# A change to a kernel

A Trainium2 kernel in raw Bass. Each change is traced through the code before it is run; then its result is given, and at the end why.

## The inputs

From the reference program:

~~~python
D_MODEL = 1024
BATCH = 1
SEQ = 512
DEPTH = 2
GRID_W = 64
CTX_LEN = 256
FOUR_GROUPS = 4
FOUR_GC = D_MODEL // 8
FOUR_WIDTH = FOUR_GROUPS * FOUR_GC
NA_HEADS = 8
NA_HEAD_DIM = D_MODEL // 16
NA_WIDTH = NA_HEADS * NA_HEAD_DIM
NA_WIN_ROWS = 8
NA_WIN_COLS = 16
POOL_SIZES = (2, 4, 8, 16)
POOL_GC = D_MODEL // len(POOL_SIZES)
MLP_HIDDEN = 4 * D_MODEL
N_MOD = 6
RMS_EPS = 1e-6
N_EVEN = (DEPTH + 1) // 2
N_ODD = DEPTH // 2
DEPTH_2 = 1
MEM_LEN = 256
HEAD_DIM = 64
NSA_HEADS = D_MODEL // 128
NSA_KV_HEADS = NSA_HEADS // 4
NSA_GROUP = NSA_HEADS // NSA_KV_HEADS
NSA_WIDTH = NSA_HEADS * HEAD_DIM
NSA_KV_WIDTH = NSA_KV_HEADS * HEAD_DIM
CMP_BLOCK = 32
CMP_STRIDE = 16
CMP_HIDDEN = 2 * HEAD_DIM
SLC_BLOCK = 64
N_SELECT = 8
WINDOW = 256
NSA_QBLOCK = SLC_BLOCK
GLA_HEADS = 4
GLA_DK = 64
GLA_DV = 128
GLA_KEY_WIDTH = GLA_HEADS * GLA_DK
GLA_VAL_WIDTH = GLA_HEADS * GLA_DV
GLA_GATE_RANK = 16
GLA_TAU = 16.0
GLA_CHUNK = 64
XATTN_HEADS = 4
XATTN_HEAD_DIM = 128
def setup_inputs(seed=0):
    out = dict(first_inputs(seed))
    for name, value in second_inputs(seed + 1).items():
        if name != "x":
            out[name + "_2"] = value
    return out
def setup_inputs(seed=0):
    import zlib
    import numpy as np
    out = dict(_drawn_inputs(seed))
    spreads = {}
    factors = {'norm1_g': 5.687,
     'q_norm_g': 8.0,
     'k_norm_g': 8.0,
     'rpb': 8.0,
     'ln_mix_g_2': 7.952,
     'nsa_gate_b_2': 8.0,
     'cmp_pos_k_2': 8.0,
     'cmp_w1_k_2': 6.755,
     'cmp_w2_k_2': 6.883,
     'cmp_pos_v_2': 7.015,
     'gla_b_alpha_2': 4.514,
     'gla_norm_g_2': 8.0,
     'ln_x_g_2': 8.0,
     'ln_mem_g_2': 8.0,
     'ln_ffn_g_2': 20.102,
     'conv_b_2': 26.399,
     'ln_final_g_2': 7.958}
    for name, (base, spread) in spreads.items():
        noise = np.random.default_rng([zlib.crc32(name.encode()), seed]).standard_normal(out[name].shape)
        drawn = base * np.exp(spread * noise) if base else spread * noise
        out[name] = __import__('jax').numpy.asarray(drawn.astype(out[name].dtype))
    for name, factor in factors.items():
        out[name] = (out[name] * factor).astype(out[name].dtype)
    return out
~~~

## The kernel

This version passes the check below. Parts that the changes do not touch are left out, as marked.

~~~python
from contextlib import ExitStack
import numpy as np
import concourse.bass as bass
from concourse import mybir
ALU = mybir.AluOpType
ACT = mybir.ActivationFunctionType
F32 = mybir.dt.float32
F32R = mybir.dt.float32r
I32 = mybir.dt.int32
X = mybir.AxisListType.X
P = 128
D = 1024
S = 512
L = 256
KT = D // P
TT = S // P
LT = L // P
# ... lines 18 to 20 left out
GRID = 64
# ... lines 22 to 36 left out
    at, where = 0, {}
# ... lines 38 to 42 left out
COL, NCOL = column_places()
def host_constants():
# ... lines 45 to 51 left out
    ident = np.eye(P, dtype=np.float32)
    halves = np.kron(np.eye(2), np.ones((HD, HD))).astype(np.float32)
    col = np.arange(GRID)
# ... lines 55 to 81 left out
        self.panels = []
# ... lines 83 to 102 left out
    def group(self, name, panels, tiles, by):
        last = self.order[-1] if self.order else None
        base = {"tile0": 0, "a": 0, "d": 0}
        if last:
            g = self.groups[last]
            base = {"tile0": g["tile0"] + g["tiles"], "a": g["a"], "d": g["d"]}
        prev = self.groups[self.order[-2]] if len(self.order) > 1 else {"a": 0, "d": 0}
        g = dict(base, panels=panels, tiles=tiles, by=by, bank0=4 * (len(self.order) % 2),
                 wait_a=prev["a"], wait_d=prev["d"], before=(base["a"], base["d"]))
        g[by] += tiles
        self.groups[name] = g
        self.order.append(name)
def build(nc, a, out, stop=99, dumps=None):
    plan = Plan()
    def kview(w):
        return w.rearrange("(k p) n -> p k n", p=P)
    def panels(w, c0, ncols=512, k=KT, k0=0):
# ... lines 120 to 124 left out
    plan.group("xv", panels(a["w_xkv_2"][0], 512), 2, "a")
    plan.group("f", panels(w_in, 0), 4, "a")
    plan.group("q", panels(w_in, 512), 4, "a")
    pk = panels(w_in, 1024)
    plan.group("k", pk, 4, "a")
    plan.group("kc", pk, 4, "a")
    pv = panels(w_in, 1536)
    plan.group("v", pv, 4, "a")
# ... lines 133 to 138 stand in the diff
            if c < 7:
# ... lines 140 to 145 stand in the diff
    plan.group("p1", pp, 4, "d")
    mlp_groups(1)
    w2 = a["w_in_2"][0]
    plan.group("qa", panels(w2, 0), 4, "a")
    plan.group("kv1", panels(w2, 512), 4, "a")
    plan.group("kv2", panels(w2, 1024, 280), 3, "a")
    plan.group("qkb", panels(w2, 1304), 4, "a")
    plan.group("vb", panels(w2, 1816), 4, "a")
# ... lines 154 to 162 left out
    plan.group("xq", panels(a["w_xq_2"][0], 0), 4, "a")
    for j in range(2):
        plan.group(f"xo{j}", panels(a["w_xo_2"][0], 512 * j, k=4), 4, "d")
    FC = [4, 4, 4, 4, 4, 2]
    for c, n in enumerate(FC):
        plan.group(f"fu{c}", panels(a["w_up_2"][0], 512 * c, P * n), n, "d")
        plan.group(f"fg{c}", panels(a["w_up_2"][0], FFN + 512 * c, P * n), n, "d")
        for j in range(2):
# ... lines 171 to 181 stand in the diff
    with ExitStack() as ctx:
        def at(name, shape, kb, dt=F32):
            t = nc.alloc_sbuf_tensor_at(name, shape, dt, offset=int(kb * 1024))
            if dumps is not None:
                dumps[name] = t
            return t
        def sem(name):
            return ctx.enter_context(nc.semaphore(name))
        B0 = 16.25
        h = at("h", [P, KT, S], B0)
        u_hi = at("u_hi", [P, KT, S], B0 + 16, F32R)
        u_lo = at("u_lo", [P, KT, S], B0 + 32, F32R)
# ... lines 194 to 200 left out
        rstd = at("rstd", [P, S], B0 + 118)
        tmp = at("tmp", [P, 2, S], B0 + 120)
        col = at("col", [P, NCOL], B0 + 124)
        ident = at("ident", [P, P], B0 + 125.25)
        ones = at("ones", [P, P], B0 + 125.75)
        halves = at("halves", [P, P], B0 + 126.25)
        modc = at("modc", [P, 2, 48, 2], B0 + 126.75)
        gcol = at("gcol", [P, 8, 8], B0 + 127.5)
        silu = at("silu", [P, KT, 2], B0 + 127.75)
        stats = at("stats", [P, 8, 32], B0 + 127.875)
        eps = at("eps", [P, 1], B0 + 128.875)
        X0 = B0 + 129
# ... lines 213 to 225 left out
        vc = at("vc", [P, LT, S], X0 + 28)
# ... lines 227 to 240 left out
        piece_acc = [[at(f"piece_acc{e}{i}", [P, S], B0 + 112 + 8 * e + 2 * i) for i in range(2)] for e in range(2)]
        piece_prod = [at(f"piece_prod{i}", [P, S], B0 + 116 + 2 * i) for i in range(2)]
# ... lines 243 to 248 stand in the diff
        qa_t = at("qa_t", [P, 4, S], X0)
        kcv_t = at("kcv_t", [P, 2, S], X0 + 8)
# ... lines 251 to 307 left out
        ps = ctx.enter_context(nc.psum_tensor("ps", [P, 8, S], F32))
# ... lines 309 to 317 left out
        mod_loaded = [sem(f"mod_loaded{i}") for i in range(2)]
        mod_added = sem("mod_added")
# ... lines 320 to 325 stand in the diff
        w_hi_ready, w_lo_ready = sem("w_hi_ready"), sem("w_lo_ready")
        w_early = sem("w_early")
        tile_done = sem("tile_done")
        free_a, free_d = sem("free_a"), sem("free_d")
# ... lines 330 to 332 left out
        n_ready = sem("n_ready")
        act_chain, dve_chain, pool_chain = sem("act_chain"), sem("dve_chain"), sem("pool_chain")
        hn_sum, hn_root = sem("hn_sum"), sem("hn_root")
        hn_sq, qk_ready = sem("hn_sq"), sem("qk_ready")
        four_loaded, cw_done, cw_ready = sem("four_loaded"), sem("cw_done"), sem("cw_ready")
        z_done, z_ready = sem("z_done"), sem("z_ready")
        four_done, four_hi, four_kept = sem("four_done"), sem("four_hi"), sem("four_kept")
# ... lines 340 to 346 left out
        cnt_loaded, pooled, pooled_hi, pooled_ready = [sem(f"pool_{x}") for x in ("cnt", "t", "hi", "ready")]
# ... lines 348 to 370 left out
        MEM, CTX, X1, X2, Y1, Y2, MIX, XAT, FF, FIN = range(10)
        ncols = {MEM: L, CTX: L}
        def gain(n, k):
            if n in (MEM, MIX, XAT, FF, FIN):
                c0 = COL[{MEM: "ln_mem", MIX: "ln_mix", XAT: "ln_x", FF: "ln_ffn", FIN: "ln_final"}[n]]
                return col[:, c0 + k:c0 + k + 1]
            return gcol[:, n, k:k + 1]
        def shift(n, k):
            l, t0, src = {CTX: (0, 0, 1), X1: (0, 0, 0), X2: (0, 24, 0), Y1: (1, 0, 0), Y2: (1, 24, 0)}[n]
            return modc[:, l, t0 + k, src:src + 1]
# ... lines 381 to 394 left out
        def after_panel(eng, n):
            kind, value = RELEASED[n]
            eng.wait_ge(tile_done if kind == "tile" else w_early, value)
        def after_groups(eng, name):
            fa, fd = group_end(name)
            if fa:
                eng.wait_ge(free_a, fa)
            if fd:
                eng.wait_ge(free_d, fd)
# ... lines 404 to 435 left out
        def residual_tile(eng, n, k):
            eng.wait_ge(free_d, G[MADE_BY[n][k // 4]]["d"] - 3 + k % 4)
        def computed(eng, name):
            eng.wait_ge(tile_done, G[name]["tile0"] + G[name]["tiles"])
        @block.sync
        def _(sp):
# ... lines 442 to 475 left out
            def load_mod(i):
# ... lines 477 to 479 left out
                sp.dma_start(mod_raw[i % 2][:, :].rearrange("p (k n) -> p k n", k=4),
                             mod_source(i // 2, 4 * (i % 2), 4)).then_inc(mod_loaded[i % 2], 16)
# ... lines 482 to 519 left out
            sp.wait_ge(four_kept, 4)
# ... lines 521 to 528 left out
            for hh in range(NH):
                for x in range(per_head * hh, per_head * (hh + 1)):
                    for e in range(2):
                        if x >= 2:
                            sp.wait_ge((mod_added, mod_scaled)[e], FIRST_K + 2 * (x - 1))
                        sp.dma_start(piece_raw[e][x % 2][:, :, :], mod_source(piece_part(e, x), 2 * (x % 4), 2))\
# ... lines 535 to 537 left out
                    load_bias(hh + 2)
            if stop <= 3:
# ... lines 540 to 549 stand in the diff
            for n in range(end + 2, second):
                load_panel(n)
            if stop <= 6:
                return
            for n in range(second, n1 + 1):
                load_panel(n)
                if n == G["kv1"]["panels"][0]:
                    sp.wait_ge(n_ready, 8 * (MIX + 1))
# ... lines 558 to 592 left out
        def _(pe):
            def norm_sum(n):
                t = ncols.get(n, S)
                for k in range(KT):
                    pe.wait_ge(sq_ready, 8 * n + k + 1)
                    nc.tensor.matmul(ps[:, SUM_BANK[n], 0:t], ones[:, :], sq[:, k % 2, 0:t], start=(k == 0),
                                     stop=(k == KT - 1)).then_inc(sq_used, 1)
            def gemm(name, products, ready=None):
                g = G[name]
                if g["wait_a"]:
                    pe.wait_ge(free_a, g["wait_a"])
                if g["wait_d"]:
                    pe.wait_ge(free_d, g["wait_d"])
                for i, n in enumerate(g["panels"]):
# ... lines 607 to 611 left out
                    for m in range(g["tiles"]):
# ... lines 613 to 621 left out
                        if i == len(g["panels"]) - 1:
                            ins.then_inc(tile_done, 1)
# ... lines 624 to 644 left out
            def when_normed(n):
                return lambda k: pe.wait_ge(n_ready, N_READY[n] + k + 1)
            def mod_columns(c):
# ... lines 648 to 660 left out
                ins.then_inc(mod_summed, 1)
# ... lines 662 to 700 left out
            gemm("kc", by_feature(uc, L))
            gemm("v", by_token(u))
# ... lines 703 to 715 stand in the diff
                    ins = nc.tensor.matmul(ps[:, g // 2, 256 * (g % 2) + P * x:256 * (g % 2) + P * x + P],
                                           dft_c[:, x, :], w_four[:, g, :], start=True, stop=True)
            ins.then_inc(cw_done, 1)
            pe.wait_ge(cw_ready, 1)
            for g in range(4):
                if g >= 1:
                    pe.wait_ge(z_ready, 2 * g)
                for m in range(TT):
                    ins = nc.tensor.matmul(ps[:, 2 + m // 2, 256 * (m % 2):256 * (m % 2) + 256],
# ... lines 725 to 730 stand in the diff
                for x in range(2):
                    for m in range(TT):
                        ins = nc.tensor.matmul(ps[:, 4 + g % 2, :], z[g % 2][:, m, P * x:P * x + P],
                                               dft[:, x, m, :], start=(x == 0 and m == 0), stop=(x == 1 and m == 3))
                ins.then_inc(four_done, 1)
            if stop <= 2:
                return
            pe.wait_ge(qk_ready, 10)
            pe.wait_ge(four_kept, 4)
# ... lines 740 to 784 left out
            def turn_out(o, n0):
                for j in range(4):
                    for i in range(TT):
                        ins = nc.tensor.transpose(ps[:, j, P * i:P * i + P], o[:, i, P * j:P * j + P], ident[:, :])
                    ins.then_inc(ot_turned, 1)
            pe.wait_ge(na_o, NUNIT)
            turn_out(o_na, 0)
            pe.wait_ge(mod_ready, 2)
# ... lines 793 to 798 stand in the diff
                pe.wait_ge(root_ready, n + 1)
                def when_hidden(c):
                    return lambda k: pe.wait_ge(a_ready, 32 * l + 4 * c + k + 1)
                gemm(f"m{l}a0", by_feature(u), when_normed(n))
                for c in range(8):
                    if c < 7:
                        gemm(f"m{l}a{c + 1}", by_feature(u))
# ... lines 806 to 817 stand in the diff
            pe.wait_ge(w_lo_ready, n + 1)
            for j in range(2):
                for m in range(4):
                    g = 2 * j + m // 2
                    c = slice(P * (m % 2), P * (m % 2) + P)
                    pe.wait_ge(pooled_ready, g + 1)
                    for kk in range(2):
                        todo = three_w(ps[:, G[f"p{j}"]["bank0"] + m, :], hi[:, 2 * g + kk, c], lo[:, 2 * g + kk, c],
# ... lines 826 to 828 left out
                    ins.then_inc(tile_done, 1)
# ... lines 830 to 893 left out
            def ns_turn(n):
# ... lines 895 to 903 left out
                nc.tensor.transpose(ps[0:NCMP, 5, 384:512], pr[:, 896:896 + NCMP], ident[:, :]).then_inc(ns_t, 1)
# ... lines 905 to 1057 left out
            pe.wait_ge(n_ready, N_READY[FIN] + 8)
# ... lines 1059 to 1068 left out
        def _(act):
            chain = [0]
            def link(ins):
                chain[0] += 1
                ins.then_inc(act_chain, 1)
                act.wait_ge(act_chain, chain[0])
            def split(n):
# ... lines 1076 to 1080 left out
                nc.scalar.copy(part_panel(w_hi, n), raw_panel(n)).then_inc(w_hi_ready, 1)
            def group(name, evacuate=None):
                g = G[name]
                for i, n in enumerate(g["panels"]):
                    if i == len(g["panels"]) - 1 and evacuate:
                        for m in range(g["tiles"]):
                            if g["by"] == "a":
                                act.wait_ge(tile_done, g["tile0"] + m + 1)
                            evacuate(m, ps[:, g["bank0"] + m, :])
                    if RELEASER[n] == name:
                        split(n + 2)
            def copy_to(dst, t=S, scale=None):
                def evacuate(m, src):
                    if scale is None:
                        nc.scalar.copy(dst(m), src[:, 0:t]).then_inc(free_a, 1)
                    else:
                        nc.scalar.mul(dst(m), src[:, 0:t], scale).then_inc(free_a, 1)
# ... lines 1098 to 1121 left out
            def scale_mod(y):
                w, k, loaded, acc, summed = mod_tile(1, y)
                act.wait_ge(*loaded)
                if k == 0 and summed > 0:
                    act.wait_ge(mod_summed, summed)
# ... lines 1127 to 1158 left out
            act.wait_ge(free_a, G["vc"]["a"])
            def head_square(n):
                src = q_t[:, n, :] if n < 4 else k_t[:, n - 4, :] if n < 8 else kc_t[:, 2 * n - 16:2 * n - 14, :]
                if n >= 2:
                    act.wait_ge(hn_sum, n - 1)
                dst = sq[:, n % 2, :]
                if n >= 8:
                    dst = dst.rearrange("p (a b) -> p a b", a=2)
                nc.scalar.activation(dst, src, ACT.Square).then_inc(hn_sq, 1)
            def head_root(n):
                act.wait_ge(hn_sum, n + 1)
                if n >= 2:
# ... lines 1171 to 1177 stand in the diff
                for x in range(2):
                    act.wait_ge(z_done, 2 * g + x + 1)
                    if g >= 2:
# ... lines 1181 to 1188 stand in the diff
                act.wait_ge(na_max, n + 1)
                nc.scalar.activation(p_na[n % 2][:, 0:S], p_na[n % 2][:, 0:S], ACT.Exp, bias=stats[:, 4, n:n + 1],
# ... lines 1191 to 1199 left out
            act.wait_ge(four_kept, 4)
            act.wait_ge(z_ready, 8)
            act.wait_ge(qk_ready, 10)
# ... lines 1203 to 1212 left out
            def turned_hi(which, dst, free):
                if free:
                    computed(act, free)
                for j in range(4):
                    act.wait_ge(ot_turned, 4 * which + j + 1)
                    nc.scalar.copy(dst(j), ps[:, j, :]).then_inc(ot_hi, 1)
# ... lines 1219 to 1221 left out
            def mlp(l, n):
                prev = "o1" if l == 0 else "p1"
                norm(n, lambda k: residual_tile(act, n, k), prev)
                def hidden(c):
                    g = G[f"m{l}a{c}"]
                    def evacuate(m, src):
# ... lines 1228 to 1230 left out
                        nc.scalar.activation(tmp[:, m % 2, :], src, ACT.Relu).then_inc(free_a, 1)
                        act.wait_ge(free_a, g["a"] - 4 + m + 1)
                        if m == 0 and c >= 2:
                            computed(act, f"m{l}b{c - 2}1")
                        nc.scalar.activation(a_hi[c % 2][:, m, :], tmp[:, m % 2, :], ACT.Square).then_inc(a_hi_ready, 1)
# ... lines 1236 to 1247 left out
            for g in range(4):
                act.wait_ge(pooled, g + 1)
                nc.scalar.copy(u_hi[:, 2 * g:2 * g + 2, :], tmp[:, :, :]).then_inc(pooled_hi, 1)
# ... lines 1251 to 1261 left out
            def window_and_gates(m, src):
                if m < 2:
                    nc.scalar.copy((kw_t[:, :], v_t[:, 1, :])[m], src).then_inc(free_a, 1)
                else:
                    act.wait_ge(gate_loaded, 16)
                    nc.scalar.activation(gate_t[:, :], src[0:3 * NH, :], ACT.Sigmoid, bias=gate_b[:, :])\
                      .then_inc(free_a, 1)
# ... lines 1269 to 1271 left out
            group("rb", lambda m, src: nc.scalar.activation(rb[:, m, :], src, ACT.Silu).then_inc(free_a, 1))
# ... lines 1273 to 1288 left out
            def ns_keep(n):
# ... lines 1290 to 1297 left out
                nc.scalar.copy(pt[0:NCMP, 896:1024], ps[0:NCMP, 5, 384:512]).then_inc(ns_pt, 1)
# ... lines 1299 to 1308 left out
            for p in range(2):
                nc.scalar.activation(gt[:, p, :], ps[:, p, :], ACT.Abs,
                                     bias=col[:, COL["b_alpha"] + p:COL["b_alpha"] + p + 1]).then_inc(act_chain, 1)
# ... lines 1312 to 1324 left out
            for hh in range(4):
# ... lines 1326 to 1335 left out
                nc.scalar.copy(og_hi[:, hh, :], tmp[:, hh % 2, :]).then_inc(go_hi, 1)
# ... lines 1337 to 1339 left out
            for j in range(4):
                group(f"mg{j}", lambda m, src, j=j: nc.scalar.activation(mg[4 * j + m][:, :], src, ACT.Sigmoid)
                      .then_inc(free_a, 1))
# ... lines 1343 to 1379 left out
            for c, nt in enumerate(FC):
                def conv(m, src, c=c):
                    t = 4 * c + m
                    act.wait_ge(tile_done, G[f"fu{c}"]["tile0"] + m + 1)
                    w0 = COL["conv_w"] + 2 * FT + t
                    nc.scalar.activation(cv[:, m, :], src, ACT.Identity, scale=col[:, w0:w0 + 1],
                                         bias=col[:, COL["conv_b"] + t:COL["conv_b"] + t + 1]).then_inc(c_ready, 1)
                group(f"fu{c}", conv)
                for m in range(nt):
                    act.wait_ge(free_d, G[f"fu{c}"]["d"] - nt + m + 1)
                    nc.scalar.activation(ub[:, m, :], cv[:, m, :], ACT.Gelu_apprx_tanh).then_inc(c_gelu, 1)
                def gated(m, src, c=c, nt=nt):
                    act.wait_ge(free_d, G[f"fg{c}"]["d"] - nt + m + 1)
                    if m == 0 and c >= 2:
                        computed(act, f"fd{c - 2}1")
                    nc.scalar.copy(a_hi[c % 2][:, m, :], tmp[:, m % 2, :]).then_inc(f_hi, 1)
# ... lines 1396 to 1402 left out
        def _(pool):
            nc.gpsimd.memset(eps[:, :], EPS)
            nc.gpsimd.memset(ones[:, :], 1.0).then_inc(ones_set, 1)
            def split(n):
# ... lines 1407 to 1409 left out
                nc.gpsimd.tensor_tensor(part_panel(w_lo, n), raw_panel(n), part_panel(w_hi, n).bitcast(F32),
                                        ALU.subtract).then_inc(w_lo_ready, 1)
# ... lines 1412 to 1416 left out
            def pool_mod(y):
                _, k, _, acc, _ = mod_tile(1, y)
# ... lines 1419 to 1421 left out
                else:
                    nc.gpsimd.tensor_tensor(acc, acc, mod_product(y), ALU.add).then_inc(mod_pooled, 1)
# ... lines 1424 to 1432 left out
            n0 = through("vc", 4)
# ... lines 1434 to 1443 left out
            n0 = through("m0b71", n0)
            if stop <= 4:
                return
            n0 = through("p1", n0)
            if stop <= 5:
                return
            n0 = through("m1b71", n0)
            if stop <= 6:
                return
            n0 = through("al", n0)
# ... lines 1454 to 1456 left out
            pool.wait_ge(free_a, G["kv2"]["a"])
            pool.wait_ge(w_lo_ready, n0)
# ... lines 1459 to 1478 left out
        def _(dve):
            chain = [0]
            def link(ins):
                chain[0] += 1
                ins.then_inc(dve_chain, 1)
                dve.wait_ge(dve_chain, chain[0])
            for n in range(16):
# ... lines 1486 to 1490 left out
                if n == 3:
                    dve.wait_ge(rows_turned, 1)
                    nc.vector.tensor_copy(col[:, :], ps[:, 4, 0:NCOL]).then_inc(col_ready, 1)
            dve.wait_ge(col_ready, 1)
            dve.wait_ge(tok_kept, 16)
            def norm(n, dst=None):
                t = ncols.get(n, S)
                dve.wait_ge(root_ready, n + 1)
                nc.vector.reciprocal(rstd[:, 0:t], root[:, 0:t]).then_inc(rstd_ready, 1)
                dve.wait_ge(rstd_ready, n + 1)
                def lower(k):
                    hi, lo = pair(n, k)
                    dve.wait_ge(n_hi_ready, PAIRED[n] + k + 1)
                    if n in (MEM, MIX, XAT, FF):
                        ins = nc.vector.tensor_tensor(lo, tmp[:, k % 2, 0:t], hi.bitcast(F32), ALU.subtract)
                    else:
                        ins = nc.vector.scalar_tensor_tensor(lo, tmp[:, k % 2, 0:t], shift(n, k), hi.bitcast(F32),
                                                             ALU.add, ALU.subtract)
                    ins.then_inc(n_ready, 1)
                if n == FIN:
                    for k in range(KT):
                        nc.vector.scalar_tensor_tensor(y[:, k, :], h[:, k, :], gain(n, k), rstd[:, :], ALU.mult,
                                                       ALU.mult).then_inc(n_ready, 1)
                    return
                if n == Y1:
                    for k in range(KT):
                        if k >= 2:
                            dve.wait_ge(n_ready, 8 * n + k - 1)
                        link(nc.vector.scalar_tensor_tensor(tmp[:, k % 2, :], h[:, k, :], gain(n, k), rstd[:, :],
                                                            ALU.mult, ALU.mult))
                        nc.vector.tensor_scalar(up[:, k, 8:8 + S], tmp[:, k % 2, :], shift(n, k), None, ALU.add)\
                          .then_inc(n_ready, 1)
                    return
                for k in range(KT):
                    if k >= 2:
                        dve.wait_ge(n_ready, 8 * n + k - 1)
                    nc.vector.scalar_tensor_tensor(tmp[:, k % 2, 0:t], source(n, k), gain(n, k), rstd[:, 0:t],
                                                   ALU.mult, ALU.mult).then_inc(t_ready, 1)
                    if k:
                        lower(k - 1)
                lower(KT - 1)
            def add_mod(y):
                w, k, loaded, acc, summed = mod_tile(0, y)
                dve.wait_ge(*loaded)
                if k == 0 and summed > 0:
                    dve.wait_ge(mod_summed, summed)
                if k == 0:
                    ins = nc.vector.tensor_scalar(acc, w, silu[:, k, 0:1], None, ALU.mult)
                else:
# ... lines 1540 to 1568 stand in the diff
                    dve.wait_ge(free_d, g["d"] - 4)
                for m in range(4):
                    dve.wait_ge(tile_done, g["tile0"] + m + 1)
                    k = 4 * j + m
                    src = ps[:, g["bank0"] + m, :]
                    if gate_of:
                        ins = nc.vector.scalar_tensor_tensor(h[:, k, :], src, gate_of(k), h[:, k, :], ALU.mult, ALU.add)
                    else:
                        ins = nc.vector.tensor_tensor(h[:, k, :], src, h[:, k, :], ALU.add)
                    ins.then_inc(free_d, 1)
            norm(MEM)
            dve.wait_ge(silu_ready, 2)
            for mk in range(FIRST_K):
# ... lines 1582 to 1588 stand in the diff
                return
            for x in range(2):
# ... lines 1591 to 1598 stand in the diff
                r = tmp[:, n % 2, :]
                if n >= 8:
                    r = r.rearrange("p (a b) -> p a b", a=2)
# ... lines 1602 to 1614 stand in the diff
            dve.wait_ge(pad_set, 1)
            nc.vector.tensor_copy(pad[:, 48:79], rpb_in[:, ::-1]).then_inc(pad_set, 1)
            def bias_ready(hh):
                dve.wait_ge(gb_loaded[hh % 2], 32 * (hh // 2 + 1))
                nc.vector.tensor_tensor(gb[hh % 2][:, :, :], gb[hh % 2][:, :, :],
                                        near[:, :].unsqueeze(1).broadcast_to([P, 14, GRID]), ALU.add)\
                   .then_inc(gb_ready, 1)
            def na_scores(n):
# ... lines 1623 to 1632 left out
                nc.vector.tensor_scalar(stats[:, 4, n:n + 1], stats[:, 0, n:n + 1], stats[:, 1, n:n + 1], -1.0,
                                        ALU.max, ALU.mult).then_inc(na_max, 1)
            def na_out(n):
# ... lines 1636 to 1639 left out
                nc.vector.tensor_scalar(o_na[:, i, HD * hh:HD * hh + HD], ps[:, 6 + n % 2, 256:256 + HD],
                                        stats[:, 6, n:n + 1], None, ALU.mult).then_inc(na_o, 1)
            bias_ready(0)
            na_scores(0)
            for n in range(NUNIT):
# ... lines 1645 to 1650 left out
                for x in pieces_after(n):
                    for mk in (2 * x, 2 * x + 1):
# ... lines 1653 to 1659 stand in the diff
                for j in range(4):
                    dve.wait_ge(ot_hi, 4 * which + j + 1)
                    nc.vector.tensor_tensor(lo(j), ps[:, j, :], hi(j).bitcast(F32), ALU.subtract).then_inc(ot_kept, 1)
# ... lines 1663 to 1668 stand in the diff
                    g = G[f"m{l}a{c}"]
                    for m in range(4):
                        t = 32 * l + 4 * c + m
                        dve.wait_ge(free_a, g["a"] - 4 + m + 1)
                        link(nc.vector.tensor_tensor(sq[:, m % 2, :], tmp[:, m % 2, :], tmp[:, m % 2, :], ALU.mult))
                        dve.wait_ge(a_hi_ready, t + 1)
                        nc.vector.tensor_tensor(a_lo[c % 2][:, m, :], sq[:, m % 2, :],
                                                a_hi[c % 2][:, m, :].bitcast(F32), ALU.subtract).then_inc(a_ready, 1)
                hidden(0)
# ... lines 1678 to 1688 stand in the diff
            norm(Y1)
            dve.wait_ge(n_ready, 8 * Y1 + 8)
            dve.wait_ge(cnt_loaded, 16)
            for g in range(4):
                src, reach = up[:, 2 * g:2 * g + 2, :], 1
                a0, a1 = 1, S + 16
                link(nc.vector.tensor_tensor(win[0][:, :, a0:a1], src[:, :, a0 - 1:a1 - 1], src[:, :, a0:a1], ALU.add))
                now = 0
                for _ in range(g):
                    a0, a1 = a0 + reach, a1 - reach
                    link(nc.vector.tensor_tensor(win[1 - now][:, :, a0:a1], win[now][:, :, a0 - reach:a1 - reach],
                                                 win[now][:, :, a0 + reach:a1 + reach], ALU.add))
                    now, reach = 1 - now, 2 * reach
                link(nc.vector.tensor_tensor(win[1 - now][:, :, 0:S], win[now][:, :, 8:8 + S],
                                             cnt[:, g:g + 1, :].broadcast_to([P, 2, S]), ALU.mult))
                if g:
                    dve.wait_ge(pooled_hi, g)
                nc.vector.tensor_tensor(tmp[:, :, :], win[1 - now][:, :, 0:S], src[:, :, 8:8 + S], ALU.subtract)\
                   .then_inc(pooled, 1)
                dve.wait_ge(pooled_hi, g + 1)
                nc.vector.tensor_tensor(u_lo[:, 2 * g:2 * g + 2, :], tmp[:, :, :],
                                        u_hi[:, 2 * g:2 * g + 2, :].bitcast(F32), ALU.subtract).then_inc(pooled_ready, 1)
# ... lines 1711 to 1714 left out
            mlp(1, Y2)
# ... lines 1716 to 1722 left out
            dve.wait_ge(free_a, G["al"]["a"])
# ... lines 1724 to 1749 left out
            def ns_scores(n):
# ... lines 1751 to 1766 left out
                nc.vector.tensor_scalar(stats[:, 0:3, n], stats[:, 0:3, n], -1.0, None, ALU.mult).then_inc(ns_max, 1)
# ... lines 1768 to 1808 left out
            nc.vector.tensor_tensor(chunks(la[1]), b[:, :, CHUNK - 1:CHUNK].broadcast_to([P, 2 * NCH, CHUNK]), b,
                                    ALU.subtract).then_inc(gla_b, 1)
# ... lines 1811 to 1814 left out
            nc.vector.tensor_tensor(kd[:, :, :], qkb[:, 2:4, :], gt[:, :, :], ALU.mult).then_inc(gla_qk, 1)
            dve.wait_ge(gla_e, 3)
            nc.vector.tensor_tensor(ks[:, :, :], qkb[:, 2:4, :], ga[:, :, :], ALU.mult).then_inc(gla_qk, 1)
# ... lines 1818 to 1842 left out
            def gla_norm(hh):
# ... lines 1844 to 1849 left out
                nc.vector.tensor_tensor(t, t, rb[:, hh, :], ALU.mult).then_inc(go_t, 1)
# ... lines 1851 to 1860 left out
            for j in range(2):
                gn, gg = G[f"bn{j}"], G[f"bg{j}"]
                for m in range(4):
                    dve.wait_ge(tile_done, gn["tile0"] + m + 1)
                    nc.vector.tensor_tensor(mixn[:, m, :], ps[:, gn["bank0"] + m, :], mg[4 * j + m][:, :], ALU.mult)\
                       .then_inc(free_d, 1)
                for m in range(4):
                    dve.wait_ge(tile_done, gg["tile0"] + m + 1)
                    k = 4 * j + m
                    nc.vector.tensor_tensor(tmp[:, m % 2, :], ps[:, gg["bank0"] + m, :], mg[8 + k][:, :], ALU.mult)\
# ... lines 1871 to 1920 left out
                    dve.wait_ge(tile_done, gg["tile0"] + m + 1)
                    dve.wait_ge(c_gelu, t + 1)
                    nc.vector.tensor_tensor(tmp[:, m % 2, :], ps[:, gg["bank0"] + m, :], ub[:, m, :], ALU.mult)\
# ... lines 1924 to 1952 left out
~~~

## The check

Each version is built for the chip and then run in the instruction-level simulator with its race detector on. The run must end, and the outputs must be finite and agree with the reference within bounds. A version can fail by a data race, a semaphore race, a deadlock, NaN or inf, wrong values, a read of memory that it has not written, or a refusal by the build. The simulator fills memory that was never written with NaN and refuses most reads of bytes that still belong to an earlier tile.

## Change 1, to the kernel above

~~~diff
--- before.py
+++ after.py
@@ -133,6 +133,7 @@
     plan.group("vc", pv, 2, "a")
     for j in range(2):
         plan.group(f"o{j}", panels(a["w_out_even"][0], 512 * j), 4, "d")
+    MOD_AFTER = {"m0b31": "mc0", "m0b61": "mc1", "m0b71": "mc2"}
     def mlp_groups(l):
         plan.group(f"m{l}a0", panels(a["w_mlp1"][l], 0), 4, "a")
         for c in range(8):
@@ -140,6 +141,8 @@
                 plan.group(f"m{l}a{c + 1}", panels(a["w_mlp1"][l], 512 * (c + 1)), 4, "a")
             for j in range(2):
                 plan.group(f"m{l}b{c}{j}", panels(a["w_mlp2"][l], 512 * j, k=4, k0=4 * c), 4, "d")
+                if f"m{l}b{c}{j}" in MOD_AFTER:
+                    plan.group(MOD_AFTER[f"m{l}b{c}{j}"], [], 4, "d")
     mlp_groups(0)
     pp = [plan.panel(a["w_pool"][0].rearrange("g (k p) n -> p (g k) n", p=P), 8, 256)]
     plan.group("p0", pp, 4, "d")
@@ -171,11 +174,11 @@
             plan.group(f"fd{c}{j}", panels(a["w_down_2"][0], 512 * j, k=n, k0=4 * c), 4, "d")
     PAN, G = plan.panels, plan.groups
     NPAN = len(PAN)
-    MOD_PARTS = 24
+    MOD_PARTS = 12
     MOD_FIRST = 4
     PIECES = (MOD_PARTS - MOD_FIRST) * 2
     def mod_source(c, k0, nk):
-        return kview(a["w_mod"][c // 12])[:, k0:k0 + nk, 512 * (c % 12):512 * (c % 12) + 512]
+        return kview(a["w_mod"][c // MOD_PARTS])[:, k0:k0 + nk, 512 * (c % MOD_PARTS):512 * (c % MOD_PARTS) + 512]
     RELEASED = plan.released()
     _lim={0:"xv",1:"vc",2:"vc",3:"vc",4:"m0b71",5:"p1",6:"m1b71",7:"al",8:"al",9:"al",10:"ow1",11:"xo1",12:"fd51"}
     LIMIT = G[_lim[stop]]["panels"][-1] if stop in _lim else NPAN - 1
@@ -243,6 +246,8 @@
         q_o = at("q_o", [P, 4, S], B0 + 24)
         a_hi = [at(f"a_hi{i}", [P, 4, S], X0 + 16 * i, F32R) for i in range(2)]
         a_lo = [at(f"a_lo{i}", [P, 4, S], X0 + 16 * i + 8, F32R) for i in range(2)]
+        mod_sums = at("mod_sums", [P, MOD_PARTS, S], X0 + 32)
+        mod_panels = [at(f"mod_panels{i}", [P, 4, S], X0 + 56 + 8 * i) for i in range(2)]
         up = at("up", [P, KT, S + 16], X0 + 32)
         win = [at(f"win{i}", [P, 2, S + 16], X0 + 49 + 4.25 * i) for i in range(2)]
         cnt = at("cnt", [P, 4, S], X0 + 58)
@@ -320,6 +325,8 @@
         mod_scaled = sem("mod_scaled")
         mod_pooled = sem("mod_pooled")
         piece_loaded = [[sem(f"piece_loaded{e}{i}") for i in range(2)] for e in range(2)]
+        mod1_loaded = [sem(f"mod1_loaded{i}") for i in range(2)]
+        mod1_added = sem("mod1_added")
         mod_summed = sem("mod_summed")
         mod_ready = sem("mod_ready")
         w_loaded = [sem(f"w_loaded{i}") for i in range(3)]
@@ -540,10 +547,21 @@
                 return
             n0 = last + 4
             end = G["m0b71"]["panels"][-1]
+            mod_after = {}
+            for c in range(8):
+                first, second = (G[f"m0b{c}{j}"]["panels"][0] for j in range(2))
+                mod_after.update({first: 3 * c, second: 3 * c + 1, second + 1: 3 * c + 2})
             for n in range(n0, end + 2):
                 load_panel(n)
+                if n in mod_after:
+                    i = mod_after[n]
+                    if i >= 2:
+                        sp.wait_ge(mod1_added, 4 * (i - 1))
+                    sp.dma_start(mod_panels[i % 2][:, :, :], mod_source(MOD_PARTS + i // 2, 4 * (i % 2), 4))\
+                      .then_inc(mod1_loaded[i % 2], 16)
             if stop <= 4:
                 return
+            sp.wait_ge(mod1_added, 8 * MOD_PARTS)
             sp.dma_start(cnt[:, :, :], a["k_cnt"]).then_inc(cnt_loaded, 16)
             n1 = G["al"]["panels"][-1]
             second = G["qa"]["panels"][0]
@@ -703,13 +721,15 @@
             gemm("vc", by_token(uc))
             if stop <= 1:
                 return
-            after_groups(pe, "vc")
-            for n in range(10):
+            def head_sum(n):
                 pe.wait_ge(hn_sq, n + 1)
                 if n >= 2:
                     pe.wait_ge(hn_root, n - 1)
                 nc.tensor.matmul(ps[:, 6 + n % 2, :], halves[:, :], sq[:, n % 2, :], start=True, stop=True)\
                   .then_inc(hn_sum, 1)
+            after_groups(pe, "vc")
+            head_sum(0)
+            head_sum(1)
             pe.wait_ge(four_loaded, 48)
             for g in range(4):
                 for x in range(2):
@@ -725,6 +745,8 @@
                                            f_t[:, g, P * m:P * m + P], cw[:, g, :], start=True, stop=True)
                     if m % 2:
                         ins.then_inc(z_done, 1)
+                head_sum(2 * g + 2)
+                head_sum(2 * g + 3)
                 pe.wait_ge(z_ready, 2 * g + 2)
                 if g >= 2:
                     pe.wait_ge(four_kept, g - 1)
@@ -793,6 +815,17 @@
             pe.wait_ge(ot_kept, 4)
             for j in range(2):
                 gemm(f"o{j}", by_feature(u))
+            def turn_mod(name):
+                g, x = G[name], int(name[2])
+                if g["wait_a"]:
+                    pe.wait_ge(free_a, g["wait_a"])
+                pe.wait_ge(free_d, g["wait_d"])
+                pe.wait_ge(mod1_added, 32 * (x + 1))
+                for m in range(4):
+                    for t in range(4):
+                        ins = nc.tensor.transpose(ps[:, g["bank0"] + m, P * t:P * t + P],
+                                                  mod_sums[:, 4 * x + m, P * t:P * t + P], ident[:, :])
+                    ins.then_inc(tile_done, 1)
             def mlp(l, n):
                 after_groups(pe, MADE_BY[n][0])
                 norm_sum(n)
@@ -806,12 +839,15 @@
                     x = lambda k, c=c: (a_hi[c % 2][:, k, :], a_lo[c % 2][:, k, :])
                     gemm(f"m{l}b{c}0", by_feature(x), when_hidden(c))
                     gemm(f"m{l}b{c}1", by_feature(x))
+                    if f"m{l}b{c}1" in MOD_AFTER and c < 7:
+                        turn_mod(MOD_AFTER[f"m{l}b{c}1"])
             mlp(0, X2)
             if stop <= 4:
                 return
             after_groups(pe, MADE_BY[Y1][0])
             norm_sum(Y1)
             pe.wait_ge(root_ready, Y1 + 1)
+            turn_mod("mc2")
             n = G["p0"]["panels"][0]
             hi = part_panel(w_hi, n).rearrange("p (k n) -> p k n", k=8)
             lo = part_panel(w_lo, n).rearrange("p (k n) -> p k n", k=8)
@@ -1171,7 +1207,10 @@
                     act.wait_ge(qk_ready, n - 1)
                 nc.scalar.activation(ga[:, n % 2, :], ps[:, 6 + n % 2, :], ACT.Sqrt, bias=eps[:, :], scale=1.0 / HD)\
                   .then_inc(hn_root, 1)
-            for n in range(10):
+            def fourier_out(g):
+                act.wait_ge(four_done, g + 1)
+                nc.scalar.copy(u_hi[:, g, :], ps[:, 4 + g % 2, :]).then_inc(four_hi, 1)
+            for n in range(2):
                 head_square(n)
                 head_root(n)
             for g in range(4):
@@ -1181,8 +1220,12 @@
                         act.wait_ge(four_done, g - 1)
                     nc.scalar.copy(z[g % 2][:, 2 * x:2 * x + 2, :],
                                    ps[:, 2 + x, :].rearrange("p (a b) -> p a b", a=2)).then_inc(z_ready, 1)
-                act.wait_ge(four_done, g + 1)
-                nc.scalar.copy(u_hi[:, g, :], ps[:, 4 + g % 2, :]).then_inc(four_hi, 1)
+                for n in range(2 * g + 2, 2 * g + 4):
+                    head_square(n)
+                    head_root(n)
+                if g:
+                    fourier_out(g - 1)
+            fourier_out(3)
             if stop <= 2:
                 return
             def na_exp_of(n):
@@ -1540,29 +1583,32 @@
                     ins = nc.vector.scalar_tensor_tensor(acc, w, silu[:, k, 0:1], acc, ALU.mult, ALU.add)
                 ins.then_inc(mod_added, 1)
                 dve.wait_ge(mod_added, y + 1)
-            def modulation(rest):
+            def modulation(stage):
                 b0, n0 = COL["b_mod"], 4 * MOD_FIRST
-                if not rest:
+                if stage == 0:
                     dve.wait_ge(mod_summed, MOD_FIRST)
                     link(nc.vector.tensor_tensor(modc[:, 0, 0:n0, :],
                                                  ps[:, 6, 0:2 * n0].rearrange("p (a b) -> p a b", b=2),
                                                  col[:, b0:b0 + n0].unsqueeze(2).broadcast_to([P, n0, 2]), ALU.add))
                     jobs = [(CTX, 8, 1, 0, "norm1"), (X1, 8, 0, 0, "norm1")]
+                elif stage == 1:
+                    dve.wait_ge(mod_summed, MOD_PARTS)
+                    link(nc.vector.tensor_tensor(modc[:, 0, n0:48, 0], ps[:, 7, 0:48 - n0], col[:, b0 + n0:b0 + 48],
+                                                 ALU.add))
+                    jobs = [(X2, 32, 0, 0, "norm2")]
                 else:
-                    dve.wait_ge(mod_summed, MOD_PARTS)
-                    nc.vector.tensor_tensor(modc[:, 0, n0:48, 0], ps[:, 7, 0:48 - n0], col[:, b0 + n0:b0 + 48], ALU.add)
-                    link(nc.vector.tensor_tensor(modc[:, 1, :, 0], ps[:, 7, 48 - n0:96 - n0], col[:, b0 + 48:b0 + 96],
-                                                 ALU.add))
-                    jobs = [(X2, 32, 0, 0, "norm2"), (Y1, 8, 0, 1, "norm1"), (Y2, 32, 0, 1, "norm2")]
+                    dve.wait_ge(free_d, G["mc2"]["d"])
+                    link(nc.vector.tensor_tensor(modc[:, 1, :, 0], modc[:, 1, :, 0], col[:, b0 + 48:b0 + 96], ALU.add))
+                    jobs = [(Y1, 8, 0, 1, "norm1"), (Y2, 32, 0, 1, "norm2")]
                 for n, t0, src, l, name in jobs:
                     c0 = COL[name] + 8 * l
                     ins = nc.vector.scalar_tensor_tensor(gcol[:, n, :], modc[:, l, t0:t0 + 8, src], 1.0,
                                                          col[:, c0:c0 + 8], ALU.add, ALU.mult)
-                if rest:
+                if stage == 2:
                     c0 = COL["pool_scale"]
                     ins = nc.vector.tensor_tensor(gcol[:, 6, :], modc[:, 1, 16:24, 0], col[:, c0:c0 + 8], ALU.mult)
                 ins.then_inc(mod_ready, 1)
-                dve.wait_ge(mod_ready, int(rest) + 1)
+                dve.wait_ge(mod_ready, stage + 1)
             def residual(name, j, gate_of=None):
                 g = G[name]
                 if g["d"] > 4:
@@ -1582,7 +1628,7 @@
                 add_mod(mk)
             if stop <= 0:
                 return
-            modulation(False)
+            modulation(0)
             norm(CTX)
             norm(X1)
             if stop <= 1:
@@ -1591,8 +1637,10 @@
                 ins = nc.vector.scalar_tensor_tensor(gcol[:, 7, x:x + 1], col[:, COL["qg"]:COL["qg"] + 1], HD ** -0.5,
                                                      halves[:, HD * x:HD * x + 1], ALU.mult, ALU.mult)
             link(ins)
-            for n in range(10):
+            def head_norm(n):
                 dve.wait_ge(hn_root, n + 1)
+                if n >= 2:
+                    dve.wait_ge(qk_ready, n - 1)
                 link(nc.vector.reciprocal(tmp[:, n % 2, :], ga[:, n % 2, :]))
                 x = q_t[:, n, :] if n < 4 else k_t[:, n - 4, :] if n < 8 else kc_t[:, 2 * n - 16:2 * n - 14, :]
                 g = gcol[:, 7, 0:1] if n < 4 else col[:, COL["kg"]:COL["kg"] + 1]
@@ -1602,13 +1650,21 @@
                 if n < 4:
                     link(nc.vector.scalar_tensor_tensor(q_o[:, n, :], x, gcol[:, 7, 1:2], r, ALU.mult, ALU.mult))
                 nc.vector.scalar_tensor_tensor(x, x, g, r, ALU.mult, ALU.mult).then_inc(qk_ready, 1)
+            def fourier_lower(g):
+                dve.wait_ge(four_hi, g + 1)
+                nc.vector.tensor_tensor(u_lo[:, g, :], ps[:, 4 + g % 2, :], u_hi[:, g, :].bitcast(F32), ALU.subtract)\
+                   .then_inc(four_kept, 1)
+            head_norm(0)
+            head_norm(1)
             dve.wait_ge(cw_done, 1)
             nc.vector.tensor_copy(cw[:, :, :].rearrange("p a b -> p (a b)"),
                                   ps[:, 0:2, :].rearrange("p a b -> p (a b)")).then_inc(cw_ready, 1)
             for g in range(4):
-                dve.wait_ge(four_hi, g + 1)
-                nc.vector.tensor_tensor(u_lo[:, g, :], ps[:, 4 + g % 2, :], u_hi[:, g, :].bitcast(F32), ALU.subtract)\
-                   .then_inc(four_kept, 1)
+                head_norm(2 * g + 2)
+                head_norm(2 * g + 3)
+                if g:
+                    fourier_lower(g - 1)
+            fourier_lower(3)
             if stop <= 2:
                 return
             dve.wait_ge(pad_loaded, 32)
@@ -1653,7 +1709,7 @@
                         add_mod(FIRST_K + mk)
             na_out(NUNIT - 2)
             na_out(NUNIT - 1)
-            modulation(True)
+            modulation(1)
             if stop <= 3:
                 return
             def turned_lo(which, hi, lo):
@@ -1663,6 +1719,26 @@
             turned_lo(0, lambda j: u_hi[:, 4 + j, :], lambda j: u_lo[:, 4 + j, :])
             for j in range(2):
                 residual(f"o{j}", j, lambda k: g_mod(0, False, k))
+            def add_mod1(i):
+                dve.wait_ge(mod1_loaded[i % 2], 16 * (i // 2 + 1))
+                acc = mod_sums[:, i // 2, :]
+                for kk in range(4):
+                    k = 4 * (i % 2) + kk
+                    if k == 0:
+                        ins = nc.vector.tensor_scalar(acc, mod_panels[i % 2][:, kk, :], silu[:, k, 0:1], None, ALU.mult)
+                    else:
+                        ins = nc.vector.scalar_tensor_tensor(acc, mod_panels[i % 2][:, kk, :], silu[:, k, 0:1], acc,
+                                                             ALU.mult, ALU.add)
+                    ins.then_inc(mod1_added, 1)
+                    dve.wait_ge(mod1_added, 4 * i + kk + 1)
+            def sum_mod(name):
+                g, x = G[name], int(name[2])
+                for m in range(4):
+                    dve.wait_ge(tile_done, g["tile0"] + m + 1)
+                    j = 4 * (4 * x + m)
+                    nc.vector.reduce_sum(modc[:, 1, j:j + 4, 0],
+                                         ps[:, g["bank0"] + m, :].rearrange("p (a b) -> p a b", a=4), X)\
+                      .then_inc(free_d, 1)
             def mlp(l, n):
                 norm(n)
                 def hidden(c):
@@ -1678,11 +1754,18 @@
                 for c in range(8):
                     if c < 7:
                         hidden(c + 1)
+                    if l == 0:
+                        add_mod1(3 * c)
                     for j in range(2):
                         residual(f"m{l}b{c}{j}", j, lambda k: g_mod(l, True, k))
+                        if l == 0:
+                            add_mod1(3 * c + 1 + j)
+                    if f"m{l}b{c}1" in MOD_AFTER:
+                        sum_mod(MOD_AFTER[f"m{l}b{c}1"])
             mlp(0, X2)
             if stop <= 4:
                 return
+            modulation(2)
             for k in range(KT):
                 nc.vector.memset(up[:, k, 0:8], 0.0)
                 nc.vector.memset(up[:, k, 8 + S:16 + S], 0.0)
~~~

### Trace

1. The diff, hunk by hunk.
   - Plan: empty-panel groups mc0, mc1 and mc2 (4 tiles, "d") after m0b31, m0b61 and m0b71. They shift tile0, d counts and bank parity.
   - `MOD_PARTS` 24 to 12, so `PIECES` 40 to 16. `mod_source` is rewritten.
   - New SBUF: `mod_sums` X0+32..56, `mod_panels` X0+56..72.
   - New semaphores: `mod1_loaded[2]`, `mod1_added`.
   - SP: 24 half-part loads, then a wait before `cnt`.
   - PE: head sums (banks 6, 7) interleaved with Fourier (banks 0 to 5); `turn_mod`.
   - ACT: heads interleaved with z copies; `fourier_out` delayed by one g.
   - DVE: `modulation` in three stages; `head_norm` and `fourier_lower` interleaved; `add_mod1`, `sum_mod`.

2. Plan arithmetic. Originally the seven groups xv..vc are indices 0..6, o0 is 7, o1 is 8, m0a0 is 9, m0b70 is 31 (bank0 4), p0 is 33 (bank0 4). Now m0b70 is 33 (bank0 4), m0b71 34 (0), mc2 35 (4), p0 36 (0), p1 37 (4). PE follows plan order: gemm m0b31, `turn_mod("mc0")`, gemm m0a5; mc2 comes before p0. So tile0 values match. `wait_d` of mc0 is the count after m0b30, whose banks it reuses. m0b40 waits for mc0's d, which the four `free_d` increments of `sum_mod` supply. `residual` waits `g["d"] - 4`, for m0b40 exactly mc0's end.

3. Parity flips for p0 and everything after it. Is a fixed bank relied on? p0 and p1 write through `G[f"p{j}"]["bank0"]`; evacuations use `g["bank0"]`. `SUM_BANK` sits in omitted lines: if it were a constant, the sum for Y2 could land in p1's half while DVE reads it. The printed lines do not show its definition, so this remains an unseen risk.

4. Does p0 write banks 0..3 before m0b71 is drained? PE first does `pe.wait_ge(pooled_ready, g + 1)`. DVE posts that after `norm(Y1)`, after `sum_mod("mc2")`, after residual m0b71. Both halves are free by then.

5. mc2 against the norm sum: m0b70's half is banks 4..7, and so is mc2's. PE waits `root_ready, Y1 + 1` before `turn_mod("mc2")`, so a sum in that half has been read. Can this cycle? ACT's squares need `free_d` up to m0b71 only, which precedes mc2. DVE does its m0b71 residual and `add_mod1(23)` before it waits on mc2's tiles. No cycle.

6. The counts. `add_mod1(i)` raises `mod1_added` by 4. DVE runs i = 3c, residual bc0, 3c+1, residual bc1, 3c+2. mc0 needs 32 = halves 0..7, done at c=2 (i up to 8, value 36). mc1 needs 64 = halves 0..15, done at c=5 (72). mc2 needs 96, complete at i=23, c=7, ahead of `sum_mod`. All are reachable without the tiles they produce.

7. Does SP block? At half i it waits `4 * (i - 1)`, meaning half i-2 is done. For c=0: i=0 and 1 do not wait; i=2 waits 4, half 0, which follows `hidden(1)`; m0a1's panels come earlier. Middle trip, c=3: i=9 waits 32, half 7, after residual m0b20; i=10 waits 36, half 8, after m0b21; i=11 waits 40, half 9, which follows `hidden(4)`, and m0a4's panels precede m0b30's. Last, i=23 is at second+1 = end+1, inside `range(n0, end + 2)`. It waits 88, half 21, following m0a7's hidden(7) and residual m0b61. No cycle. `second` is reassigned to qa's panel before its later use. `n0 = last + 4` depends on an omitted `last`; if that is vc's last panel, m0b00's panel lies beyond it.

8. Semaphore uniqueness: each `mod1_loaded` slot has one DMA in flight. DMA i is issued after half i-2 was added, which itself waited the full 16. The Trainium skill asks for one semaphore per in-flight slot because partial counts from two DMAs can mix; that holds here.

9. Memory. X0 = 145.25, so the end is 217.25 KiB, inside 224. In mlp(0) `a_hi`/`a_lo` cover X0..X0+32, no overlap. First DMA into `mod_panels`: it follows `load_panel` of m0b00's panel. With three raw slots and release two panels back, that panel needs a split waiting on o1's gemm, which follows `ot_kept` and so the attention; the body of `load_panel` is omitted. `mod_sums` is first written by `tensor_scalar` at k == 0, so no unwritten read. It is first written after the o residuals' `tile_done`.

10. The end of the region: `cnt` at X0+58 overlaps `mod_panels`; SP waits `mod1_added, 8 * MOD_PARTS` = 96, when the last read is finished. `up` and `win` overlap `mod_sums`; DVE writes them after `modulation(2)`, behind mc2's `tile_done`. Only the last of four transposes increments, but the Trainium skill's TensorE page says matmuls complete in program order.

11. Arithmetic of the column sum: acc[p, 128t+q] holds the partial for row residue p. The transpose gives ps[q, 128t+p]; the reduction over X of [P,4,128] yields [P,4] into columns 4·(4x+m)+t, the wanted 128-column tile. For x=2, m=3, j=44 and the slice is 44:48. Operands are fp32, transpose lands in PSUM, the VectorE reduce has one PSUM input and SBUF output. Legal.

12. `modulation(2)` waits `free_d` at mc2's end, adds the bias in place under `link`, then builds the Y1, Y2 and pool gains. `mod_ready` goes 1, 2, 3; PE's wait of 2 still follows stage 1's read of bank 7, since that link precedes it. Stage 1 reads 32 columns, parts 4..11. `piece_part`, `pieces_after` and `mod_columns` are omitted, so whether 16 pieces follow from `PIECES` cannot be checked; `per_head` too is defined there.

13. Fourier interleave, liveness. g=0: PE does z, then `head_sum(2)` waiting `hn_sq` 3; ACT issues it after z copies on `z_done` 1 and 2. `cw_ready` needs `head_norm(1)`, thus `hn_root` 2 from `head_sum(1)`, issued earlier. g=2: PE waits `four_kept` 1; DVE's `fourier_lower(0)` follows heads 4 and 5, whose sums PE issued at g=1, and `four_hi` 1 follows ACT's head 5. g=3: `four_kept` 2 follows heads 6 and 7 from g=2. Last heads 8, 9; the tails `fourier_out(3)`, `fourier_lower(3)` match `four_done` 4.

14. Banks and slots there: `head_sum(n)` waits `hn_root` n-1 before reusing bank 6+n%2; `fourier_lower` waits `four_hi`, so ACT and DVE do not share bank 4+g%2. z banks are guarded by `z_ready` 2g, z slots by `four_done` g-1. `q_o` (B0+24..32) is u_hi tiles 4..7, while `fourier_out` writes tiles 0..3. tmp reuse is covered by `qk_ready` n-1. Addresses of z, cw, ga and sq are omitted; z and cw are now live together with ga, so an alias there would race. The gate on the Fourier loads is omitted as well.

15. Weighing. No printed line yields a fault. Residual risks are unseen constants: `SUM_BANK` after the parity flip, piece scheduling, and aliasing of z or cw. The riskiest new access is the DMA of `cnt` over `mod_panels`, closed by `sp.wait_ge(mod1_added, 8 * MOD_PARTS)`. The forecast is a pass.

Verdict before the run: it passes the check (chance of passing: 78 in 100).

### Result

The version deadlocked.

~~~text
DeadlockException: Deadlock detected!
simulate(): machine quiescent with 21 timeline(s) still parked — deadlock:
  core 0 I-11575: parked on SemWait { wait: SyncWait { sync_type: semaphore, id: 126, ant_name: Some("w_loaded0"), wait_mode: sem_ge_imm, wait_value: Some(272), wait_reg: None }, receive_overhead_ns: 4 }
  core 0 I-13264: parked on SemWait { wait: SyncWait { sync_type: semaphore, id: 129, ant_name: Some("w_hi_ready"), wait_mode: sem_ge_imm, wait_value: Some(49), wait_reg: None }, receive_overhead_ns: 35 }
  core 0 I-14882: parked on SemWait { wait: SyncWait { sync_type: semaphore, id: 121, ant_name: Some("mod1_loaded0"), wait_mode: sem_ge_imm, wait_value: Some(176), wait_reg: None }, receive_overhead_ns: 7 }
[cut]
~~~

## Trying a fix

DVE is the engine parked on `mod1_loaded0` at 176 = 16 * (20 // 2 + 1): `add_mod1(20)`, after residual m0b61. That half is never loaded. `mod_after.update(...)` keys it by `second + 1` of c=6. There is no group m0a8, so that panel is `first` of c=7 (m0b70), and 21 overwrites 20. SP issues 21, then must stop before 22, which waits for `mod1_added` 84, that is half 20. The waits for 272 on `w_loaded0` and 49 on `w_hi_ready` fit panel 48, likely p0's, behind that stop; the split code is left out and the message is cut. A repair can issue 20, then 21, at the shared panel. A list per panel does so; the other keys are distinct.

~~~diff
--- before.py
+++ after.py
@@ -551,9 +551,9 @@
             for c in range(8):
                 first, second = (G[f"m0b{c}{j}"]["panels"][0] for j in range(2))
-                mod_after.update({first: 3 * c, second: 3 * c + 1, second + 1: 3 * c + 2})
+                for x, place in enumerate((first, second, second + 1)):
+                    mod_after.setdefault(place, []).append(3 * c + x)
             for n in range(n0, end + 2):
                 load_panel(n)
-                if n in mod_after:
-                    i = mod_after[n]
+                for i in mod_after.get(n, ()):
                     if i >= 2:
                         sp.wait_ge(mod1_added, 4 * (i - 1))
~~~

All 24 halves are now issued, in order. At m0b70's panel, half 20 waits for 76 and half 21 for 80; DVE reaches both through m0b60's residual, whose panel is already loaded. Half 22 then waits for 84, which half 20 supplies, and 96 becomes reachable. No space or count changes. The code past this stop has not yet run: the three extra groups flip bank halves from p0 on, and the unseen `SUM_BANK` may hide a second fault. A pass is more likely than not. Chance of passing: 80 in 100.

The patched version passed the check.

The pass confirms that half 20's missing load was the fault: all 24 halves arrive and the Y1 stage is reached. The patch cures it. It adds no semaphore or new wait condition, gives up no part of the change, and leaves no printed place with the same slip. Two points of the try rest on left-out lines: that panel 48 is p0's, and that a k = 4 group takes one panel, so that `second + 1` of c=6 is m0b70's panel. The simulator run raised no `SUM_BANK` fault, but the patched version was not run on a chip.

## Why change 1 failed

A wait can be met only by increments that some engine issues, and a dict keeps one value per key. The rule comes from the code: `mod1_loaded` is raised only by the loads that `mod_after` schedules. The load of half 22 would bring `mod1_loaded0` to 176 as well, but it cannot stand in here, because SP first waits for `mod1_added` 84, which needs half 20. Before the change there was neither this schedule nor a wait on it in `mlp`. A chip would hang too; the Trainium skill's page on debugging hangs lists unsatisfiable semaphore waits among the causes (not run).

The trace in hindsight. Step 7 went wrong. It ran c = 0, c = 3 and i = 23 and closed with "No cycle", assuming that all 24 halves had separate keys. Expanding the dict at c = 6 and c = 7 against `if c < 7:` gives 23 keys. The trace's own wait of 88 for i = 23 needs half 21, which DVE cannot reach without half 20.

Step 1's "24 half-part loads" is false: the dict schedules 23. Step 6 called all counts reachable and step 10 relied on 96. Both fail, since `mod1_added` stops at 80. Step 8's "one DMA in flight" holds but says nothing about whether every DMA is issued. Step 15's "No printed line yields a fault" is false as well: the `mod_after` loop and the plan's `if c < 7:` are both printed.

Step 2 counted seven groups before o0. The printed groups put `end` at panel 45 if a k = 8 group takes two panels, while the message fits 47. The absolute indices and banks there, and the banks named in steps 4 and 5, are thus likely off, though the order argument does not depend on them. The fears about `SUM_BANK` and aliasing in steps 3 and 14 were not borne out: the patched version passed with those parts unchanged.

To carry over. When loads are scheduled through a dict with computed keys such as `second + 1`, list the keys, above all for trips where the plan drops a group, and check that no key repeats, or that entries sharing a key are all kept, so that every load the consumer waits for is issued.
